# A change to a kernel

A Trainium2 kernel in Tile. Each change is traced through the code before it is run; then its result is given, and at the end why.

## The inputs

From the reference program:

~~~python
D_MODEL = 1024
BATCH = 1
SEQ = 512
DEPTH = 1
DEC_BATCH = 8
DEC_SEQ = 4
PAST_LEN = 1024
PAGE_SIZE = 128
A_HEADS = 8
A_HEAD_DIM = 64
A_WIDTH = A_HEADS * A_HEAD_DIM
B_HEADS = 4
B_KEY_DIM = 128
B_VAL_DIM = 128
B_KEY_WIDTH = B_HEADS * B_KEY_DIM
B_WIDTH = B_HEADS * B_VAL_DIM
MIX_WIDTH = A_WIDTH + B_WIDTH
PROJ_SPLITS = (A_WIDTH, A_WIDTH, A_WIDTH, B_KEY_WIDTH, B_KEY_WIDTH, B_WIDTH, B_WIDTH)
IN_WIDTH = 3 * A_WIDTH + 2 * B_KEY_WIDTH + 2 * B_WIDTH
MOBA_BLOCK = 256
MOBA_TOPK = 3
Q_CHUNK = 64
HG_CHUNK = 16
N_BUCKETS = 32
REL_MAX_DIST = 4096
D_FF = 2816
NORM_EPS = 1e-6
NEG_INF = -1e30
kernel_name = 'hymba_moba_hgrn2_macaron_step'
_drawn_inputs = setup_inputs
def setup_inputs(seed: int = 0) -> dict:
    key = jax.random.key(seed)
    ks = jax.random.split(key, 24)
    n_pages = PAST_LEN // PAGE_SIZE
    n_used = DEC_BATCH * n_pages
    n_phys = n_used + n_used // 4
    def nrm(k, shape, scale):
        return scale * jax.random.normal(k, shape, jnp.float32)
    def gain(k, shape):
        return 1.0 + 0.02 * jax.random.normal(k, shape, jnp.float32)
    page_table = jax.random.permutation(ks[5], n_phys)[:n_used].reshape(DEC_BATCH, n_pages).astype(jnp.int32)
    return {
        'x_prompt': nrm(ks[0], (BATCH, SEQ, D_MODEL), 1.0),
        'x_sample': nrm(ks[1], (DEC_BATCH, DEC_SEQ, D_MODEL), 1.0),
        'cache_k': nrm(ks[2], (DEPTH, n_phys, PAGE_SIZE, A_HEADS, A_HEAD_DIM), 1.0),
        'cache_v': nrm(ks[3], (DEPTH, n_phys, PAGE_SIZE, A_HEADS, A_HEAD_DIM), 1.0),
        'state_hgrn': nrm(ks[4], (DEPTH, DEC_BATCH, B_HEADS, B_KEY_DIM, B_VAL_DIM), 0.5),
        'page_table': page_table,
        'rel_bias_table': nrm(ks[6], (N_BUCKETS, A_HEADS), 0.5),
        'lb_logits': nrm(ks[7], (DEPTH + 1, B_KEY_WIDTH), 1.0),
        'ffn1_norm': gain(ks[8], (DEPTH, D_MODEL)),
        'ffn1_gate': nrm(ks[9], (DEPTH, D_MODEL, D_FF), D_MODEL ** -0.5),
        'ffn1_up': nrm(ks[10], (DEPTH, D_MODEL, D_FF), D_MODEL ** -0.5),
        'ffn1_down': nrm(ks[11], (DEPTH, D_FF, D_MODEL), D_FF ** -0.5),
        'mix_norm': gain(ks[12], (DEPTH, D_MODEL)),
        'w_in': nrm(ks[13], (DEPTH, D_MODEL, IN_WIDTH), D_MODEL ** -0.5),
        'q_norm': gain(ks[14], (DEPTH, A_HEAD_DIM)),
        'k_norm': gain(ks[15], (DEPTH, A_HEAD_DIM)),
        'hgrn_out_norm': gain(ks[16], (DEPTH, B_WIDTH)),
        'w_out': nrm(ks[17], (DEPTH, MIX_WIDTH, D_MODEL), MIX_WIDTH ** -0.5),
        'ffn2_norm': gain(ks[18], (DEPTH, D_MODEL)),
        'ffn2_gate': nrm(ks[19], (DEPTH, D_MODEL, D_FF), D_MODEL ** -0.5),
        'ffn2_up': nrm(ks[20], (DEPTH, D_MODEL, D_FF), D_MODEL ** -0.5),
        'ffn2_down': nrm(ks[21], (DEPTH, D_FF, D_MODEL), D_FF ** -0.5),
    }
def setup_inputs(seed=0):
    import zlib
    import numpy as np
    out = dict(_drawn_inputs(seed))
    spreads = {}
    factors = {'ffn1_norm': 6.325,
     'q_norm': 200.0,
     'k_norm': 26.833,
     'hgrn_out_norm': 159.987,
     'ffn2_norm': 26.22,
     'rel_bias_table': 57.36,
     'cache_k': 3.148,
     'cache_v': 3.152}
    for name, (base, spread) in spreads.items():
        noise = np.random.default_rng([zlib.crc32(name.encode()), seed]).standard_normal(out[name].shape)
        drawn = base * np.exp(spread * noise) if base else spread * noise
        out[name] = __import__('jax').numpy.asarray(drawn.astype(out[name].dtype))
    for name, factor in factors.items():
        out[name] = (out[name] * factor).astype(out[name].dtype)
    return out
~~~

## The kernel

This version passes the check below. Parts that the changes do not touch are left out, as marked.

~~~python
from contextlib import ExitStack, contextmanager
import numpy as np
import concourse.bacc as bacc
import concourse.bass as bass
import concourse.tile as tile
from concourse import mybir
from concourse.bass_utils import run_bass_kernel_spmd
F32 = mybir.dt.float32
F32R = mybir.dt.float32r
I32 = mybir.dt.int32
U8 = mybir.dt.uint8
AF = mybir.ActivationFunctionType
ALU = mybir.AluOpType
AX = mybir.AxisListType
PSUM = bass.MemoryType.PSUM
DRAM = bass.MemoryType.DRAM
D = 1024
KD = D // 128
SEQ = 512
DB = 8
DS = 4
NS = DB * DS
T = SEQ + NS
HT = T // 2
FF = 2816
NFF = FF // 128
FGROUPS = ((0, 8), (8, 8), (16, 6))
AW = 512
HEADS = 8
HD = 64
BH = 4
PAST = 1024
PAGE = 128
NPHYS = 80
EPS = 1e-6
NEG = -1e30
SCALE = HD ** -0.5
COLS = {"qa": 0, "ka": 512, "va": 1024, "qb": 1536, "fb": 2048, "ib": 2560, "gb": 3072}
BUCKET_STARTS = (16, 23, 32, 46, 64, 91, 128, 182, 256, 363, 512, 725, 1024)
RLEN = 1155
RTOP = 1027
RWIN = 639
MAGIC = 1597463007.0
NZ = 4
OVER = 0.0027
MANUAL = True
PRIO = {"head": 4, "prompt": 1, "rest": 2, "score": 0}
IN_ORDER = [(n, int(j)) for n, j in (x.split(":") for x in (
# ... lines 49 to 78 left out
class Engine:
    BASE = {"dve": 0.07, "act": 0.1, "pool": 0.15}
    ELEM = {"dve": 1.04e-3, "act": 0.83e-3, "pool": 2.0e-3}
    def __init__(self, order, part, real):
        self.order, self.part, self.real = order, part, real
    @staticmethod
    def tensors(args, kw):
        for x in list(args) + list(kw.values()):
            t = getattr(x, "tensor", x)
            if hasattr(t, "name") and hasattr(x, "shape"):
                yield t.name
    @staticmethod
    def free(ap):
        n = 1
        for d in ap.shape[1:]:
            n *= d
        return n
    def __getattr__(self, op):
        real = getattr(self.real, op)
        def call(*args, **kw):
            r = real(*args, **kw)
            names = list(self.tensors(args, kw))
            if op == "dma_start":
                self.order.dma(self.part, 4 * args[1].shape[0] * self.free(args[1]), names)
            elif op == "indirect_dma_start":
                self.order.dma(self.part, 4 * args[0].shape[0] * self.free(args[0]),
                               names + [args[3].ap.tensor.name], 1.0)
            else:
                self.order.spend(self.part, self.cost(op, args, kw), names, op)
            return r
# ... lines 109 to 124 left out
class Order:
    def __init__(self):
        self.free = dict.fromkeys(("pe", "dve", "act", "pool", "sp", "dma"), 0.0)
        self.written, self.touched, self.slots = {}, {}, {}
        self.t = 0.0
        self.count = 0
        self.chains = []
    def arrival(self, tile):
        self.t = max(self.t, self.written.get(tile.tensor.name, 0.0))
    def born(self, pool, tag, bufs, name):
        q = self.slots.setdefault((id(pool), tag), [])
        if len(q) == bufs:
            old = q.pop(0)
            self.written[name] = self.touched[name] = self.touched.get(old, 0.0)
        q.append(name)
    def start(self, part, names):
        s = self.free[part]
        for i, n in enumerate(names):
            t = self.touched.get(n, 0.0) if i == 0 else self.written.get(n, 0.0)
            s = max(s, t + 0.1)
        return s
    def spend(self, part, cost, names, op):
        if part == "pe":
            s = self.free[part]
            for n in names[1:]:
                s = max(s, self.written.get(n, 0.0) + 0.1)
            if names[0] not in self.open:
                s = max(s, self.touched.get(names[0], 0.0) + 0.1)
            self.open = {names[0]}
# ... lines 154 to 163 left out
    def dma(self, part, size, names, cost=0.06):
        s = self.start(part, names)
        self.free[part] = s + cost
        e = max(self.free["dma"], s + cost + 1.5) + size / 330e3
        self.free["dma"] = e
        for n in names:
            self.touched[n] = max(e, self.touched.get(n, 0.0))
        self.written[names[0]] = e + 0.3
    def spawn(self, gen, prio=0):
        self.count += 1
        c = {"gen": gen, "ready": self.t, "prio": prio, "wait": None, "n": self.count}
        self.chains.append(c)
    def step(self, c):
        self.t = c["ready"]
        try:
            c["wait"] = next(c["gen"])
        except StopIteration:
            self.chains.remove(c)
        c["ready"] = self.t
    def run(self, backbone):
        wait, done = None, False
        def able(c):
            return c["wait"] is None or c["wait"]()
        while not done or self.chains:
            now = self.free["pe"]
            ready = [c for c in self.chains if able(c)]
            due = [c for c in ready if c["ready"] <= now]
            if due:
                self.step(min(due, key=lambda c: (c["prio"], c["n"])))
            elif not done and (wait is None or wait()):
                self.t = 0.0
                try:
                    wait = next(backbone)
                except StopIteration:
                    done = True
            else:
                assert ready, "every chain waits for another"
                c = min(ready, key=lambda c: c["ready"])
                self.free["pe"] = max(now, c["ready"])
                self.step(c)
class Core:
    def __init__(self, nc, order):
        self.tensor = Engine(order, "pe", nc.tensor)
        self.vector = Engine(order, "dve", nc.vector)
        self.scalar = Engine(order, "act", nc.scalar)
        self.gpsimd = Engine(order, "pool", nc.gpsimd)
        self.sync = Engine(order, "sp", nc.sync)
        self.allow_non_contiguous_dma = nc.allow_non_contiguous_dma
class Build:
    def __init__(self, tc, a, o, ctx):
        self.tc, self.a, self.o, self.ctx = tc, a, o, ctx
        self.order = Order()
        self.nc = Core(tc.nc, self.order)
        self.n = self.nmm = self.nsm = 0
        self.px_kind = None
    def tl(self, pool, shape, tag, dt=F32, bufs=1):
        self.n += 1
        t = pool.tile(list(shape), dt, name=f"{tag}_{self.n}", tag=tag, bufs=bufs)
        self.order.born(pool, tag, bufs, t.name)
        return t
    def mm2(self):
        self.nmm += 1
        pool = self.px if self.px_kind == "mm" and self.nmm % 2 else self.ps
        return self.tl(pool, [128, 2, 512], "mm")
    def sm(self):
        self.nsm += 1
        if self.px_kind == "sm" and self.nsm % 3 == 0:
            return self.tl(self.px, [128, 512], "sm", bufs=2)
        return self.tl(self.ps, [128, 512], "sm", bufs=4)
    @contextmanager
    def psum_rest(self, kind):
        with self.tc.tile_pool(name="psum_" + kind, bufs=1, space=PSUM) as self.px:
            self.px_kind = kind
            yield
            self.px_kind = None
    @staticmethod
    def halves(x):
        return x.rearrange("p (h t) -> p h t", h=2)
    @staticmethod
    def tiles(x):
        return x.rearrange("p (i c) -> p i c", i=4)
    def weight_blocks(self):
        a, out = self.a, []
        def block(m, r0, nk, c0):
            out.append((m[r0:r0 + 128 * nk, c0:c0 + 128], nk))
        def ffn(p):
            for g0, ng in FGROUPS:
                for f in range(g0, g0 + ng):
                    block(a[p + "_gate"][0], 0, KD, 128 * f)
                    block(a[p + "_up"][0], 0, KD, 128 * f)
                for m in range(KD):
                    block(a[p + "_down"][0], 128 * g0, ng, 128 * m)
        ffn("ffn1")
        for n, j in IN_ORDER:
            block(a["w_in"][0], 0, KD, COLS[n] + 128 * j)
        for m in range(KD):
            block(a["w_out"][0], 0, KD, 128 * m)
        ffn("ffn2")
        return out
    def w_dma(self):
        if self.w_loaded < len(self.blocks):
            src, nk = self.blocks[self.w_loaded]
            raw = self.tl(self.wp, [128, 8, 128], "raw", bufs=2)
            self.nc.sync.dma_start(raw[:, :nk], src.rearrange("(k p) m -> p k m", p=128))
            self.w_raw.append((raw, nk))
            self.w_loaded += 1
    def w_split(self):
        if self.w_raw:
            nc = self.nc
            raw, nk = self.w_raw.pop(0)
            hi = self.tl(self.wp, [128, 8, 128], "whi", F32R, bufs=2)
            lo = self.tl(self.wp, [128, 8, 128], "wlo", F32R, bufs=2)
            nc.scalar.copy(hi[:, :nk], raw[:, :nk])
            nc.vector.tensor_tensor(lo[:, :nk], raw[:, :nk], hi[:, :nk].bitcast(F32), op=ALU.subtract)
            self.w_ready.append((hi, lo))
    def first_weights(self):
        nc = self.nc
        src, nk = self.blocks[self.w_loaded]
        self.w_loaded += 1
        raw = self.tl(self.wp, [128, 8, 128], "raw", bufs=2)
        hi = self.tl(self.wp, [128, 8, 128], "whi", F32R, bufs=2)
        lo = self.tl(self.wp, [128, 8, 128], "wlo", F32R, bufs=2)
        parts = [slice(i, i + nk // 2) for i in (0, nk // 2)]
        def load(i):
            nc.sync.dma_start(raw[:, parts[i]], src.rearrange("(k p) m -> p k m", p=128)[:, parts[i]])
        def split(i):
            k = parts[i]
            nc.scalar.copy(hi[:, k], raw[:, k])
            nc.vector.tensor_tensor(lo[:, k], raw[:, k], hi[:, k].bitcast(F32), op=ALU.subtract)
        return (hi, lo), load, split
    def next_w(self):
        if not self.w_ready:
            self.w_split()
            self.w_dma()
        w = self.w_ready.pop(0)
        if not self.w_ready:
            self.w_split()
        if len(self.w_raw) < 2:
            self.w_dma()
        return w
    def gemm_unit(self, ps, w, k, x, first, last):
        nc = self.nc
        (hi, lo), (xh, xl) = w, x
        for i, (ww, xx) in enumerate(((hi, xh), (hi, xl), (lo, xh))):
            for h in range(2):
                nc.tensor.matmul(ps[:, h, :HT], ww[:, k], xx[:, h * HT:(h + 1) * HT],
                                 start=first and i == 0, stop=last and i == 2)
    def gemm(self, ps, x, nk, order=None):
        w = self.next_w()
        ks = order or range(nk)
        for n, k in enumerate(ks):
            self.gemm_unit(ps, w, k, x[k], n == 0, n == nk - 1)
            yield
    def split_x(self, src, k, scale, pool=None):
        nc = self.nc
        hi = self.tl(pool or self.xp, [128, T], f"xh{k}", F32R)
        lo = self.tl(pool or self.xp, [128, T], f"xl{k}", F32R)
        if scale is None:
            nc.scalar.copy(hi, src)
            nc.vector.tensor_tensor(lo, src, hi.bitcast(F32), op=ALU.subtract)
        else:
            nc.scalar.activation(hi, src, AF.Identity, scale=scale)
            nc.vector.scalar_tensor_tensor(lo, src, scale, hi.bitcast(F32), op0=ALU.mult, op1=ALU.subtract)
        return hi, lo
    def rsqrt(self, src, scale, n, tag):
        nc = self.nc
        v = self.tl(self.sp, [128, n], "v_" + tag)
        nc.vector.tensor_scalar(v, src, scale, EPS, op0=ALU.mult, op1=ALU.add)
        yi = self.tl(self.sp, [128, n], "y_" + tag, I32, bufs=2)
        t = self.tl(self.sp, [128, n], "t_" + tag)
        nc.vector.tensor_scalar(yi, v.bitcast(I32), 1, None, op0=ALU.logical_shift_right)
        nc.vector.tensor_scalar(yi, yi, -1.0, MAGIC, op0=ALU.mult, op1=ALU.add)
        y = yi.bitcast(F32)
        for _ in range(3):
            nc.vector.tensor_tensor(t, y, y, op=ALU.mult)
# ... lines 339 to 342 left out
    def norm_add(self, m, x):
        nc = self.nc
        if m == 0:
            self.sq = self.tl(self.sp, [128, T], "sqsum")
            nc.scalar.activation(self.sq, x, AF.Square)
        else:
            s = self.tl(self.sp, [128, T], "sq1", bufs=2)
            nc.scalar.activation(s, x, AF.Square)
            (nc.vector if m == KD - 1 else nc.gpsimd).tensor_tensor(self.sq, self.sq, s, op=ALU.add)
    def norm(self):
# ... lines 353 to 355 left out
        pa, pb = self.sm(), self.sm()
        for i, t0 in enumerate(self.TOK0):
            p = pa[:, 128 * i:128 * i + 128] if i < 4 else pb[:, :128]
            nc.tensor.matmul(p, self.sq[:, t0:t0 + 128], self.ones, start=True, stop=True)
        v = self.tl(self.sp, [128, 5], "nv")
        nc.vector.tensor_copy(v[:, :4], self.tiles(pa)[:, :, 0])
# ... lines 362 to 365 left out
        for i in range(5):
            p = pa[:, 128 * i:128 * i + 128] if i < 4 else pb[:, :128]
            nc.tensor.matmul(p, r[:, i:i + 1].to_broadcast([128, 128]), self.ident, start=True, stop=True)
        R = self.tl(self.sp, [128, T], "R")
        nc.vector.tensor_copy(R[:, :SEQ], pa)
        nc.scalar.copy(R[:, SEQ:], pb[:, 96:128])
        self.R = R
    def have_R(self):
        return self.R is not None
    def hidden(self, pool, i, pg):
        nc = self.nc
# ... lines 377 to 381 left out
        def then(pu):
            h = self.tl(pool, [128, T], "t_h", bufs=2)
            nc.vector.tensor_tensor(self.halves(h), pu[:, :, :HT], self.halves(s), op=ALU.mult)
            hi = self.tl(pool, [128, T], f"hh{i}", F32R)
            lo = self.tl(pool, [128, T], f"hl{i}", F32R)
            nc.scalar.copy(hi, h)
            nc.vector.tensor_tensor(lo, h, hi.bitcast(F32), op=ALU.subtract)
            return hi, lo
        return then
    def ffn(self, pool, x, xg, done, first=None):
        nc = self.nc
        for g0, ng in FGROUPS:
            hs = []
            late = []
            for f in range(g0, g0 + ng):
                if f == 0 and first:
                    for tag, p in zip(("t_s", "t_h"), first):
                        d = self.tl(pool, [128, T], tag, bufs=2)
                        nc.scalar.copy(self.halves(d), p[:, :, :HT])
                        late.append(self.halves(d))
                    continue
                pg = self.mm2()
                yield from self.gemm(pg, xg, KD)
                if late or self.R is None:
                    pu = self.mm2()
                    yield from self.gemm(pu, xg, KD)
                    yield self.have_R
                    if late:
# ... lines 410 to 413 left out
                then = self.hidden(pool, f - g0, pg)
                pu = self.mm2()
                yield from self.gemm(pu, xg, KD)
                hs.append(then(pu))
            for m in range(KD):
                pd = self.mm2()
                yield from self.gemm(pd, hs, ng)
                nc.vector.scalar_tensor_tensor(self.halves(x[m]), pd[:, :, :HT], 0.5, self.halves(x[m]),
                                               op0=ALU.mult, op1=ALU.add)
                if g0 + ng == NFF:
                    done(m)
    def setup(self):
        nc, a, ctx, tc = self.nc, self.a, self.ctx, self.tc
        self.cp = ctx.enter_context(tc.tile_pool(name="const", bufs=1))
        self.sp = ctx.enter_context(tc.tile_pool(name="small", bufs=1))
        self.wp = ctx.enter_context(tc.tile_pool(name="weights", bufs=1))
        self.xp = ctx.enter_context(tc.tile_pool(name="xg", bufs=1))
        self.ps = ctx.enter_context(tc.tile_pool(name="psum", bufs=1, space=PSUM))
        self.dp = ctx.enter_context(tc.tile_pool(name="scratch", bufs=1, space=DRAM))
        fc = self.cp.tile([128, 142], F32, name="fc")
# ... lines 434 to 438 left out
        self.ones = self.cp.tile([128, 128], F32, name="ones")
        nc.vector.memset(self.ones, 1.0)
        self.gains = self.cp.tile([128, 3, KD], F32, name="gains")
    def small(self, rp):
        nc, a = self.nc, self.a
        loads = []
        def load(dst, src):
            loads.append((dst, src))
        self.lm = self.cp.tile([128, 7, 64], U8, name="lm")
        self.lmi = rp.tile([128, 7, 64], I32, name="lmi")
        load(self.lmi, a["lmask"].rearrange("p (l c) -> p l c", l=7))
        self.qkg = self.cp.tile([128, 2], F32, name="qkg")
        for i, n in enumerate(("k_norm", "q_norm")):
            for h in range(2):
                load(self.qkg[64 * h:64 * h + 64, i:i + 1], a[n].rearrange("l d -> d l"))
        self.gkrow = self.cp.tile([128, 2, HD], F32, name="gkrow")
# ... lines 455 to 457 left out
        self.hgain = self.cp.tile([128, BH], F32, name="hgain")
        load(self.hgain, a["hgrn_out_norm"].rearrange("l (h v) -> v (l h)", h=BH))
        self.lbl = self.cp.tile([128, 2, BH], F32, name="lbl")
        for i in range(2):
            load(self.lbl[:, i], a["lb_logits"][i].rearrange("(h k) -> k h", h=BH))
        self.pt = self.cp.tile([128, DB], I32, name="pt")
# ... lines 464 to 467 left out
        self.ic = self.cp.tile([128, 5], I32, name="ic")
        load(self.ic, a["iconst"])
        self.tab = rp.tile([33, HEADS], F32, name="tab")
        nc.gpsimd.memset(self.tab[32:33], NEG)
        load(self.tab[:32], a["rel_bias_table"])
        self.oh = rp.tile([33, RLEN], F32, name="oh")
        load(self.oh, a["onehot"])
        self.rs = rp.tile([HEADS, RLEN], F32, name="rsb")
        for dst, src in loads:
            self.order.t = self.order.free["pe"] + 4.0
            yield
            with nc.allow_non_contiguous_dma(reason="small vectors laid over partitions"):
                nc.sync.dma_start(dst, src)
        self.order.t = self.order.free["pe"] + 10.0
        yield
        self.small_setup()
    def small_setup(self):
# ... lines 485 to 487 left out
        mx = self.cp.tile([128, BH], F32, name="lbmax")
# ... lines 489 to 494 left out
        fs = self.cp.tile([128, 3, BH], F32, name="fscale")
# ... lines 496 to 499 left out
        self.idx = self.cp.tile([128, DB, 4], I32, name="idx")
# ... lines 501 to 503 left out
        for c0 in range(0, RLEN, 512):
            n = min(512, RLEN - c0)
            p = self.sm()
            nc.tensor.matmul(p[:HEADS, :n], self.tab, self.oh[:, c0:c0 + n], start=True, stop=True)
            nc.vector.tensor_copy(self.rs[:, c0:c0 + n], p[:HEADS, :n])
        rd = self.dp.tile([HEADS, RLEN], F32, name="rbias")
        nc.sync.dma_start(rd, self.rs)
        self.rp = self.dp.tile([HEADS, 128, RWIN], F32, name="rprompt")
        nc.sync.dma_start(self.rp, bass.AP(tensor=rd.tensor, offset=rd.offset + RLEN - RWIN,
                                           ap=[[RLEN, HEADS], [0, 128], [1, RWIN]]))
        self.rq = self.dp.tile([HEADS, DS, RLEN], F32, name="rsample")
        nc.sync.dma_start(self.rq, bass.AP(tensor=rd.tensor, offset=rd.offset,
                                           ap=[[RLEN, HEADS], [0, DS], [1, RLEN]]))
    def load_x(self, p, x):
        nc, a = self.nc, self.a
        gr = p.tile([3 * KD, 128], F32, name="grow")
        for i, n in enumerate(("ffn1_norm", "mix_norm", "ffn2_norm")):
            nc.scalar.dma_start(gr[KD * i:KD * i + KD], a[n].rearrange("l (k p) -> (l k) p", p=128))
        s = p.tile([NS, D], F32, name="xins")
        nc.scalar.dma_start(s, a["x_sample"].rearrange("b t d -> (b t) d"))
        xin = p.tile([128, 4, D], F32, name="xin")
        src = a["x_prompt"][0].rearrange("(i p) d -> p i d", p=128)
        def load(c, n):
            nc.sync.dma_start(xin[:, :, c:c + n], src[:, :, c:c + n])
        self.blocks = self.weight_blocks()
        self.w_loaded, self.w_raw, self.w_ready = 0, [], []
        w = [self.first_weights() for _ in range(2)]
        load(0, 128)
# ... lines 532 to 543 left out
        def turn(k):
            if k < KD:
                turned[k] = ps = self.sm()
                for i in range(4):
                    nc.tensor.transpose(ps[:, 128 * i:128 * i + 128], xin[:, i, 128 * k:128 * k + 128], self.ident)
        def take(k):
            if k % 2:
                nc.vector.tensor_copy(x[k][:, :SEQ], turned[k])
            else:
                nc.scalar.copy(x[k][:, :SEQ], turned[k])
            xg.append(self.split_x(x[k], k, self.gains[:, 0, k:k + 1]))
        turn(0)
        pss = self.sm()
        for k in range(KD):
            nc.tensor.transpose(pss[:, NS * k:NS * k + NS], s[:, 128 * k:128 * k + 128], self.ident[:NS, :NS])
        xs = p.tile([128, KD, NS], F32, name="xs")
        nc.vector.tensor_copy(xs, pss[:, :KD * NS].rearrange("p (k t) -> p k t", k=KD))
        for k in range(KD):
            nc.gpsimd.tensor_copy(x[k][:, SEQ:], xs[:, k])
        turn(1)
        w[0][2](0)
        take(0)
        ps = [self.mm2(), self.mm2()]
        LAG = 3
        for n in range(KD + LAG):
            turn(n + 2)
            if n == 1:
                w[0][2](1)
            if n + 1 < KD:
                take(n + 1)
            if n == 1:
                w[1][2](0)
            if n == 2:
                w[1][2](1)
            if n < KD:
                self.norm_add(n, x[n])
            for m in range(2):
                k = n - LAG * m
                if 0 <= k < KD:
                    self.gemm_unit(ps[m], w[m][0], k, xg[k], k == 0, k == KD - 1)
                if n == 4 and m == 0:
                    self.w_dma()
                    self.w_dma()
                if n == KD - 1 and m == 0:
                    self.w_split()
        self.w_split()
        self.w_dma()
        self.w_dma()
        return xg, ps
    def ffn1(self, xspill):
        nc = self.nc
        with self.tc.tile_pool(name="ffn1", bufs=1) as pool, self.tc.tile_pool(name="relb", bufs=1) as rp, \
                self.psum_rest("mm"):
            x = [pool.tile([128, T], F32, name=f"x{k}") for k in range(KD)]
            with self.tc.tile_pool(name="xin", bufs=1) as p:
                xg, first = self.load_x(p, x)
            self.order.spawn(self.norm())
            self.R = None
            self.order.spawn(self.small(rp))
            out = []
            def done(m):
                out.append(self.split_x(x[m], m, self.gains[:, 1, m:m + 1]))
                self.norm_add(m, x[m])
                nc.sync.dma_start(xspill[m], x[m])
            yield from self.ffn(pool, x, xg, done, first)
        self.R = None
        self.order.spawn(self.norm())
        self.xg = out
    def project(self, pool, tag, scale=None, bufs=1):
        nc = self.nc
        ps = self.mm2()
        yield from self.gemm(ps, self.xg, KD)
        yield self.have_R
        z = self.tl(pool, [128, T], tag, bufs=bufs)
        if scale is None:
            nc.vector.tensor_tensor(self.halves(z), ps[:, :, :HT], self.halves(self.R), op=ALU.mult)
        else:
            nc.vector.scalar_tensor_tensor(self.halves(z), ps[:, :, :HT], scale, self.halves(self.R),
                                           op0=ALU.mult, op1=ALU.mult)
        return z
    def to_tokens(self, z, dst, dst_s, eng=None):
        nc = self.nc
        ps, p2 = self.sm(), self.sm()
        for i in range(4):
            nc.tensor.transpose(ps[:, 128 * i:128 * i + 128], z[:, 128 * i:128 * i + 128], self.ident)
        nc.tensor.transpose(p2[:NS, :128], z[:, SEQ:], self.ident)
        nc.scalar.copy(dst, self.tiles(ps))
        nc.vector.tensor_copy(dst_s, p2[:NS, :128])
    def pair_qk(self, j, zk, zq):
        nc, mp = self.nc, self.mp
        yield
        p1, p2, p3 = self.sm(), self.sm(), self.sm()
# ... lines 636 to 665 left out
        for h in range(2):
            nc.tensor.matmul(p3[64 * h:64 * h + 64, :NS], r[96:128, 18 + h:19 + h].to_broadcast([NS, 64]),
                             self.ident[96:128, 96:128], start=True, stop=True)
        kn = self.tl(mp, [128, SEQ], "kn", bufs=2)
        nc.scalar.activation(kn, p1, AF.Identity, scale=self.qkg[:, 0:1])
# ... lines 671 to 684 left out
    def pair_v(self, j, z):
        nc, mp = self.nc, self.mp
        yield
        vt = self.tl(mp, [128, 4, 128], "vt", bufs=2)
        self.to_tokens(z, vt, self.vs[:, 128 * j:128 * j + 128])
        nc.sync.dma_start(self.o["v_prompt"][0, 0].rearrange("(i p) h d -> p i (h d)", p=128)
                          [:, :, 128 * j:128 * j + 128], vt)
        self.vts[j] = vt
        self.nv += 1
        self.z_free += 1
        if self.nv == 4:
            nc.sync.dma_start(self.o["v_sample"][0].rearrange("b t h d -> (b t) (h d)"), self.vs)
    def bias_load(self, j):
        for hh in range(2):
            B = self.tl(self.mp, [128, 512], f"bias{hh}", bufs=self.NBIAS)
            self.nc.sync.dma_start(B, bass.AP(tensor=self.rp.tensor,
                                              offset=self.rp.offset + (2 * j + hh) * 128 * RWIN + 127,
                                              ap=[[RWIN - 1, 128], [1, 512]]))
            self.bias[2 * j + hh] = B
    def prompt_tile(self, j, i):
        nc, mp = self.nc, self.mp
        kn, qn, rq = self.pair[j]
        vt = self.vts[j]
        n = 128 * (i + 1)
        yield lambda: self.ntile[j] >= i - 1
        s, P = [], []
        for hh in range(2):
            hs = slice(64 * hh, 64 * hh + 64)
            ps = self.sm()
            nc.tensor.matmul(ps[:, :n], qn[hs, 128 * i:128 * i + 128], kn[hs, :n], start=True, stop=True)
            x = self.tl(mp, [128, 512], f"sc{hh}", bufs=2)
            nc.vector.scalar_tensor_tensor(x[:, :n], ps[:, :n], rq[:, 2 * i + hh:2 * i + hh + 1],
                                           self.bias[2 * j + hh][:, 384 - 128 * i:512], op0=ALU.mult, op1=ALU.add)
            st = self.tl(mp, [128, 3], f"st{hh}", bufs=2)
            nc.vector.tensor_reduce(st[:, 0:1], x[:, :n], axis=AX.X, op=ALU.max, negate=True)
            nc.scalar.activation(x[:, :n], x[:, :n], AF.Exp, bias=st[:, 0:1], accum_out=st[:, 1:2])
            nc.vector.reciprocal(st[:, 2:3], st[:, 1:2])
# ... lines 722 to 743 left out
    def prompt_pair(self, j):
        yield lambda: self.nqk > j and self.nv > j and self.done_prompt >= j
        for i in range(4):
            self.order.spawn(self.prompt_tile(j, i), PRIO["prompt"])
        yield lambda: self.ntile[j] == 4
        if j + self.NBIAS < 4:
            self.bias_load(j + self.NBIAS)
        self.done_prompt += 1
    def sample_setup(self):
        nc, mp = self.nc, self.mp
        self.KS = mp.tile([128, 4, NS], F32, name="KS")
        self.QB = mp.tile([128, DB * 32 + 24], F32, name="QB")
        nc.gpsimd.memset(self.QB, 0.0)
        self.vs = mp.tile([NS, 512], F32, name="vs")
        self.AS = mp.tile([128, 4, NS], F32, name="AS")
        sb = mp.tile([128, PAST + DS], F32, name="sbias")
# ... lines 760 to 770 left out
    def gather(self, src, b, q, tag, bufs):
        t = self.tl(self.mp, [128, 1024], tag, bufs=bufs)
        rows = src[0].rearrange("n (r s) h d -> (n r) (s h d)", s=2)
        self.nc.gpsimd.indirect_dma_start(t, None, rows,
                                          bass.IndirectOffsetOnAxis(ap=self.idx[:, b, q:q + 1], axis=0))
        return t.rearrange("p (s c) -> p s c", s=2)
    def load_k(self, b, q):
        self.kq[b, q] = self.gather(self.a["cache_k"], b, q, "K", self.NK)
    def load_v(self, b, q):
        self.vq[b, q] = self.gather(self.a["cache_v"], b, q, "V", self.NV)
    @staticmethod
    def ahead(b, q, n):
        x = 4 * b + q + n
        return (x // 4, x % 4) if x < 4 * DB else None
    def sample_scores(self, b):
        nc, mp = self.nc, self.mp
        SC = self.tl(mp, [128, PAST + NS], "SC", bufs=2)
        G = self.tl(mp, [128, 5, 4], "G", bufs=2)
        for q in range(4):
            K = self.kq.pop((b, q))
            self.order.arrival(K)
            yield
            KT = self.tl(mp, [128, 4, 2, 128], "KT", bufs=self.NKT)
            for jp in range(2):
# ... lines 795 to 801 left out
                nc.scalar.copy(dst, ps)
            nx = self.ahead(b, q, self.NK)
            if nx:
                self.load_k(*nx)
            yield
            S = self.sm()[:, :256]
            for j in range(4):
                nc.tensor.matmul(S[32 * j:32 * j + 32], self.QB[:, 32 * b + 8 * j:32 * b + 8 * j + 32],
                                 KT[:, j].rearrange("p a b -> p (a b)"), start=True, stop=True)
            nc.vector.scalar_tensor_tensor(SC[:, 256 * q:256 * q + 256], S, SCALE,
                                           self.sbias[:, 256 * q:256 * q + 256], op0=ALU.mult, op1=ALU.add)
            nc.vector.tensor_reduce(G[:, q], S.rearrange("p (i n q) -> p n i q", i=2, n=4), axis=AX.XY, op=ALU.add)
        own = self.sm()
        for j in range(4):
            nc.tensor.matmul(own[32 * j:32 * j + 32, :DS], self.QB[:, 32 * b + 8 * j:32 * b + 8 * j + 32],
                             self.KS[:, j, DS * b:DS * b + DS], start=True, stop=True)
        nc.gpsimd.memset(SC[:, PAST:], NEG)
        oc = slice(PAST + DS * b, PAST + DS * b + DS)
        nc.vector.scalar_tensor_tensor(SC[:, oc], own[:, :DS], SCALE, self.sbias[:, PAST:], op0=ALU.mult, op1=ALU.add)
        self.scored[b] = (SC, G)
    def sample_rest(self, b):
        nc, mp = self.nc, self.mp
        SC, G = self.scored.pop(b)
# ... lines 825 to 836 left out
        nc.vector.tensor_reduce(bm[:, 4:5], SC[:, oc], axis=AX.X, op=ALU.max)
        nc.vector.tensor_reduce(nm, bm, axis=AX.X, op=ALU.max, negate=True)
        nc.vector.tensor_scalar(eb, pen, nm, None, op0=ALU.add)
        for n in range(4):
# ... lines 841 to 843 left out
        PT = self.tl(mp, [128, 8 * 32 + 24], "PT")
        nc.gpsimd.memset(PT[:, 256:], 0.0)
        PO = self.tl(mp, [NS, 32 + 24], "PO")
# ... lines 847 to 854 left out
        ps = self.sm()
# ... lines 856 to 864 left out
        for q in range(4):
# ... lines 866 to 868 left out
            V = self.vq.pop((b, q))
            for i in range(2):
                ii = 2 * q + i
                for j in range(4):
                    nc.tensor.matmul(o[32 * j:32 * j + 32, :128], PT[:, 32 * ii + 8 * j:32 * ii + 8 * j + 32],
                                     V[:, i, 128 * j:128 * j + 128], start=ii == 0, stop=False)
            nx = self.ahead(b, q, self.NV)
            if nx:
                self.load_v(*nx)
        for j in range(4):
            nc.tensor.matmul(o[32 * j:32 * j + 32, :128], PO[:, 8 * j:8 * j + 32],
                             self.vs[:, 128 * j:128 * j + 128], start=False, stop=True)
        ob = self.tl(mp, [128, 128], "ob")
        nc.vector.tensor_scalar(ob, o[:, :128], rs, None, op0=ALU.mult)
# ... lines 883 to 890 left out
    def first_gathers(self):
        yield lambda: self.nqk >= 3
        for i in range(self.NK):
            self.load_k(i // 4, i % 4)
        yield lambda: self.nqk == 4
        for i in range(self.NV):
            self.load_v(i // 4, i % 4)
    def samples_scores(self):
        yield lambda: self.nqk == 4
        for b in range(DB):
            if b >= 2:
                yield lambda b=b: self.soft_done >= b - 1
            yield from self.sample_scores(b)
            yield
    def samples_rest(self):
        for b in range(DB):
            yield lambda b=b: b in self.scored and self.nv == 4
            yield from self.sample_rest(b)
            yield
    def hgrn_head(self, h, zf, zq, zi):
        nc, mp, a = self.nc, self.mp, self.a
# ... lines 912 to 922 left out
        V = self.tl(mp, [128, 4, 128], "hV")
# ... lines 924 to 929 left out
        def lr(x, n, w):
            v = x[:, :n].rearrange("p (m two w) -> p m two w", two=2, w=w)
            return v[:, :, 0], v[:, :, 1]
        def prepare(lv):
            w = 1 << lv
            n = T if lv < 2 else SEQ
            if lv == 0:
                KH = k
            else:
                KH = self.tl(mp, [128, T], "hkh", bufs=2)
# ... lines 940 to 943 left out
            QH = self.tl(mp, [128, T // 2], "hqh", bufs=2)
# ... lines 945 to 952 left out
        at = self.tl(mp, [128, 4, 128], "at")
# ... lines 954 to 961 left out
        ps, p2 = self.sm(), self.sm()
        for i in range(4):
            nc.tensor.matmul(ps[:, 128 * i:128 * i + 128], k[:, 128 * i:128 * i + 128], q[:, 128 * i:128 * i + 128],
                             start=True, stop=True)
        nc.tensor.matmul(p2[:NS, :NS], k[:, SEQ:], q[:, SEQ:], start=True, stop=True)
        nc.vector.tensor_tensor(at, self.tiles(ps), self.ident[:, None, :].to_broadcast([128, 4, 128]), op=ALU.mult)
        nc.vector.tensor_tensor(ats[:, :NS], p2[:NS, :NS], self.ident[:NS, :NS], op=ALU.mult)
        b128 = self.tl(mp, [128, 2, 128], "b128")
        b256 = self.tl(mp, [128, 2, 2, 128], "hkt")
        for lv in range(9):
            w = 1 << lv
            KH, QH = hold
# ... lines 974 to 980 left out
            if lv < 7:
                for i in range(4):
                    nc.tensor.matmul(ps[:, 128 * i:128 * i + 128], KH[:, 128 * i:128 * i + 128],
                                     QH[:, 128 * (i // 2):128 * (i // 2) + 128], start=True, stop=True)
                if lv < 2:
                    p2 = self.sm()
                    nc.tensor.matmul(p2[:NS, :16], KH[:, SEQ:], QH[:, 256:272], start=True, stop=True)
                dst = at.rearrange("p i (m two w) -> p i m two w", two=2, w=w)[:, :, :, 1]
                msk = self.lm[:, lv, None, :].to_broadcast([128, 4, 64]).rearrange("p i (m w) -> p i m w", w=w)
# ... lines 990 to 997 left out
            elif lv == 7:
                for i in range(2):
                    nc.tensor.matmul(ps[:, 128 * i:128 * i + 128], KH[:, 256 * i:256 * i + 128],
                                     QH[:, 128 * i:128 * i + 128], start=True, stop=True)
                nc.scalar.copy(b128, ps[:, :256].rearrange("p (i c) -> p i c", i=2))
            else:
                for i in range(2):
                    nc.tensor.matmul(ps[:, 256 * i:256 * i + 256], KH[:, 128 * i:128 * i + 128], QH[:, :256],
                                     start=True, stop=True)
                nc.scalar.copy(b256, ps.rearrange("p (i j c) -> p i j c", i=2, j=2))
            yield
# ... lines 1009 to 1018 left out
        for i in range(4):
# ... lines 1020 to 1022 left out
            if i >= 2:
                terms += [(b256[:, s, i - 2], V[:, s]) for s in range(2)]
            for n, (aa, vv) in enumerate(terms):
                nc.tensor.matmul(po[:, 128 * i:128 * i + 128], aa, vv, start=n == 0, stop=n == len(terms) - 1)
        ot = self.tl(mp, [128, 4, 128], "ot")
        ms = self.tl(mp, [128, 6], "ms")
# ... lines 1029 to 1043 left out
        ps = self.sm()
# ... lines 1045 to 1049 left out
        for g in range(2):
# ... lines 1051 to 1064 left out
                x = p2[:, :256].rearrange("p (b x) -> p b x", b=DB)[:, :, :DS]
                if h in self.rec_set:
                    nc.vector.scalar_tensor_tensor(rec[:, :SEQ], p1, gn, rec[:, :SEQ], op0=ALU.mult, op1=ALU.mult)
                    nc.vector.scalar_tensor_tensor(rs, x, gn, rs, op0=ALU.mult, op1=ALU.mult)
                else:
                    nc.scalar.activation(rec[:, :SEQ], p1, AF.Identity, scale=gn)
                    nc.vector.tensor_scalar(rs, x, gn, None, op0=ALU.mult)
                self.rec_set.add(h)
                self.recd.add(h)
            ps = self.sm()
            nc.tensor.matmul(ps, kts, vm.rearrange("p b v -> p (b v)"), start=True, stop=True)
            nc.vector.tensor_tensor(s, s, ps.rearrange("p (b v) -> p b v", b=4), op=ALU.add)
            nc.sync.dma_start(self.o["state_sample"][0, 4 * g:4 * g + 4, h].rearrange("b k v -> k b v"), s)
        self.heads_done = h + 1
    def gate(self, j, z):
        nc = self.nc
        first = j not in self.rec_set
        t = self.rec[j] if first else self.tl(self.sp, [128, T], "sq1", bufs=2)
        nc.scalar.activation(t, z, AF.Tanh)
        nc.vector.scalar_tensor_tensor(t, t, 1.0, z, op0=ALU.add, op1=ALU.mult)
        if not first:
            nc.vector.tensor_tensor(self.rec[j], self.rec[j], t, op=ALU.mult)
        self.rec_set.add(j)
        self.gated.add(j)
    def heads(self):
        for h in range(BH):
            yield lambda h=h: h in self.zs
            yield from self.hgrn_head(h, *self.zs.pop(h))
            yield
    def split_mixed(self, parts):
        nc = self.nc
        for ready, k in parts:
            yield ready
            if k < 4:
                nc.vector.tensor_copy(self.attn[k][:, SEQ:], self.AS[:, k])
            self.mixed[k] = self.split_x(self.attn[k] if k < 4 else self.rec[k - 4], k, None)
    NBIAS, NK, NV, NKT = 1, 3, 3, 1
    def mix(self):
        nc = self.nc
        with self.tc.tile_pool(name="mix", bufs=1) as mp, self.psum_rest("sm"):
            self.mp = mp
            self.attn = [mp.tile([128, T], F32, name=f"attn{j}") for j in range(4)]
            self.rec = [mp.tile([128, T], F32, name=f"rec{j}") for j in range(4)]
            self.pair, self.vts, self.bias, self.kq, self.vq = {}, {}, {}, {}, {}
            self.scored, self.zs = {}, {}
            self.ntile = [0] * 4
            self.nqk = self.nv = self.done_prompt = self.soft_done = self.rest_done = 0
            self.heads_done = 0
            self.rec_set, self.gated, self.recd = set(), set(), set()
            self.z_used, self.z_free = 0, 0
            self.sample_setup()
            for j in range(self.NBIAS):
                self.bias_load(j)
            spawn = self.order.spawn
            for j in range(4):
                spawn(self.prompt_pair(j), 1)
            spawn(self.first_gathers(), 0)
            spawn(self.heads(), PRIO["head"])
            spawn(self.samples_rest(), PRIO["rest"])
            spawn(self.samples_scores(), PRIO["score"])
            zp = {}
            for n, j in IN_ORDER:
                if n == "gb":
                    yield lambda: self.z_used - self.z_free < NZ
                    z = yield from self.project(mp, "z", 0.5, bufs=NZ)
                    self.z_used += 1
                    self.z_free += 1
                    self.gate(j, z)
                    continue
                if n in ("ka", "va"):
                    yield lambda j=j: j < 2 or self.done_prompt >= j - 1
                if n != "gb":
                    yield lambda: self.z_used - self.z_free < NZ
                z = yield from self.project(mp, "z", 0.5 if n in ("fb", "qb") else None, bufs=NZ)
                self.z_used += 1
                zp[n, j] = z
                if n == "qa":
                    c = self.order.spawn(self.pair_qk(j, zp["ka", j], z), 0)
                elif n == "va":
                    self.order.spawn(self.pair_v(j, z), 0)
                elif n == "ib":
                    self.zs[j] = (zp["fb", j], zp["qb", j], z)
            self.mixed = {}
            parts = [(lambda h=h: h in self.gated and h in self.recd, 4 + h) for h in range(3)]
            parts += [(lambda: self.rest_done == DB and self.done_prompt == 4, j) for j in range(4)]
            parts += [(lambda: 3 in self.gated and 3 in self.recd, 7)]
            self.order.spawn(self.split_mixed(parts), 1)
            self.wo = self.mm2()
            w = self.next_w()
            for i, (_, k) in enumerate(parts):
                yield lambda i=i: len(self.mixed) > i
                self.gemm_unit(self.wo, w, k, self.mixed[k], i == 0, i == KD - 1)
                yield
            yield lambda: self.heads_done == BH
            self.mix_order = [k for _, k in parts]
    def ffn2(self, xspill):
        nc = self.nc
        with self.tc.tile_pool(name="ffn2", bufs=1) as pool, self.psum_rest("mm"):
            x = [pool.tile([128, T], F32, name=f"y{k}") for k in range(KD)]
            for k in range(KD):
                nc.gpsimd.dma_start(x[k], xspill[k])
            xg = []
            for m in range(KD):
                if m == 0:
                    ps = self.wo
                else:
                    ps = self.mm2()
                    yield from self.gemm(ps, self.mixed, KD, self.mix_order)
                nc.vector.tensor_tensor(self.halves(x[m]), ps[:, :, :HT], self.halves(x[m]), op=ALU.add)
                xg.append(self.split_x(x[m], m, self.gains[:, 2, m:m + 1], pool))
                self.norm_add(m, x[m])
            self.R = None
            self.order.spawn(self.norm())
            out = self.o["y_prompt"][0].rearrange("(i p) d -> p i d", p=128)
            out_s = self.o["y_sample"].rearrange("b t d -> (b t) d")
            def store(m):
                yield
                y = self.tl(pool, [128, 4, 128], "yt", bufs=2)
                ys = self.tl(pool, [NS, 128], "ys", bufs=2)
                self.to_tokens(x[m], y, ys)
                nc.sync.dma_start(out[:, :, 128 * m:128 * m + 128], y)
                nc.sync.dma_start(out_s[:, 128 * m:128 * m + 128], ys)
                self.stored += 1
            self.stored = 0
            yield from self.ffn(pool, x, xg, lambda m: self.order.spawn(store(m)))
            yield lambda: self.stored == KD
    def run(self):
        self.setup()
        xspill = [self.dp.tile([128, T], F32, name=f"xs{k}") for k in range(KD)]
        def backbone():
            yield from self.ffn1(xspill)
            yield from self.mix()
            yield from self.ffn2(xspill)
        if MANUAL:
            with self.tc.manual_schedule():
                self.order.run(backbone())
        else:
            self.order.run(backbone())
OUTPUTS = {
    "y_prompt": (1, SEQ, D), "y_sample": (DB, DS, D),
    "k_prompt": (1, 1, SEQ, HEADS, HD), "v_prompt": (1, 1, SEQ, HEADS, HD),
    "state_prompt": (1, 1, BH, 128, 128),
    "k_sample": (1, DB, DS, HEADS, HD), "v_sample": (1, DB, DS, HEADS, HD),
    "state_sample": (1, DB, BH, 128, 128),
}
def kernel(**inputs):
# ... lines 1211 to 1214 left out
    a = {n: nc.dram_tensor(n, list(v.shape), mybir.dt.from_np(v.dtype), kind="ExternalInput").ap()
         for n, v in arrays.items()}
    o = {n: nc.dram_tensor(n, list(s), F32, kind="ExternalOutput").ap() for n, s in OUTPUTS.items()}
    with tile.TileContext(nc) as tc, ExitStack() as ctx:
        Build(tc, a, o, ctx).run()
    nc.finalize()
# ... lines 1221 to 1223 left out
~~~

## The check

Each version is built for the chip and then run in the instruction-level simulator with its race detector on. The run must end, and the outputs must be finite and agree with the reference within bounds. A version can fail by a data race, a semaphore race, a deadlock, NaN or inf, wrong values, a read of memory that it has not written, or a refusal by the build. The simulator fills memory that was never written with NaN and refuses most reads of bytes that still belong to an earlier tile. Tile gives a tile its slot at its first write; tiles of one tag take their slots in the order in which the code first writes them, while other ready work may be reordered; a deadlock over slots is found when the kernel is built. The race detector takes semaphore waits and drains, with what follows from them, as order. Queue order serves between TensorE's matmuls and transposes, except in the row-tile case below; on another engine it does not order a compute instruction's write after an earlier compute instruction's read, whatever the distance. It also counts as data races, when nothing orders them, two engines on one PSUM bank and 32-partition quadrant, reads included; two matmuls from different row tiles of one tiling mode into one bank and quadrant; and two Pool instructions in which different Q7 cores both read or both write the same 16 partitions, the cores being counted from each operand's start partition. A wait on an engine's compute instruction covers its earlier compute instructions. Most reads of SBUF or PSUM bytes last written under another tensor's name are refused, padding included.

## Change 1, to the kernel above

~~~diff
--- before.py
+++ after.py
@@ -1,4 +1,4 @@
-from contextlib import ExitStack, contextmanager
+from contextlib import ExitStack
 import numpy as np
 import concourse.bacc as bacc
 import concourse.bass as bass
@@ -214,28 +214,16 @@
         self.tc, self.a, self.o, self.ctx = tc, a, o, ctx
         self.order = Order()
         self.nc = Core(tc.nc, self.order)
-        self.n = self.nmm = self.nsm = 0
-        self.px_kind = None
+        self.n = 0
     def tl(self, pool, shape, tag, dt=F32, bufs=1):
         self.n += 1
         t = pool.tile(list(shape), dt, name=f"{tag}_{self.n}", tag=tag, bufs=bufs)
         self.order.born(pool, tag, bufs, t.name)
         return t
     def mm2(self):
-        self.nmm += 1
-        pool = self.px if self.px_kind == "mm" and self.nmm % 2 else self.ps
-        return self.tl(pool, [128, 2, 512], "mm")
+        return self.tl(self.ps, [128, 2, 512], "mm", bufs=2)
     def sm(self):
-        self.nsm += 1
-        if self.px_kind == "sm" and self.nsm % 3 == 0:
-            return self.tl(self.px, [128, 512], "sm", bufs=2)
         return self.tl(self.ps, [128, 512], "sm", bufs=4)
-    @contextmanager
-    def psum_rest(self, kind):
-        with self.tc.tile_pool(name="psum_" + kind, bufs=1, space=PSUM) as self.px:
-            self.px_kind = kind
-            yield
-            self.px_kind = None
     @staticmethod
     def halves(x):
         return x.rearrange("p (h t) -> p h t", h=2)
@@ -592,8 +580,7 @@
         return xg, ps
     def ffn1(self, xspill):
         nc = self.nc
-        with self.tc.tile_pool(name="ffn1", bufs=1) as pool, self.tc.tile_pool(name="relb", bufs=1) as rp, \
-                self.psum_rest("mm"):
+        with self.tc.tile_pool(name="ffn1", bufs=1) as pool, self.tc.tile_pool(name="relb", bufs=1) as rp:
             x = [pool.tile([128, T], F32, name=f"x{k}") for k in range(KD)]
             with self.tc.tile_pool(name="xin", bufs=1) as p:
                 xg, first = self.load_x(p, x)
@@ -1101,7 +1088,7 @@
     NBIAS, NK, NV, NKT = 1, 3, 3, 1
     def mix(self):
         nc = self.nc
-        with self.tc.tile_pool(name="mix", bufs=1) as mp, self.psum_rest("sm"):
+        with self.tc.tile_pool(name="mix", bufs=1) as mp:
             self.mp = mp
             self.attn = [mp.tile([128, T], F32, name=f"attn{j}") for j in range(4)]
             self.rec = [mp.tile([128, T], F32, name=f"rec{j}") for j in range(4)]
@@ -1149,24 +1136,31 @@
             parts += [(lambda: self.rest_done == DB and self.done_prompt == 4, j) for j in range(4)]
             parts += [(lambda: 3 in self.gated and 3 in self.recd, 7)]
             self.order.spawn(self.split_mixed(parts), 1)
-            self.wo = self.mm2()
-            w = self.next_w()
-            for i, (_, k) in enumerate(parts):
-                yield lambda i=i: len(self.mixed) > i
-                self.gemm_unit(self.wo, w, k, self.mixed[k], i == 0, i == KD - 1)
-                yield
+            self.wo = [(m, self.mm2(), self.next_w()) for m in range(2)]
+            LAG = 3
+            for n in range(KD + LAG):
+                for m, ps, w in self.wo:
+                    i = n - LAG * m
+                    if 0 <= i < KD:
+                        k = parts[i][1]
+                        yield lambda i=i: len(self.mixed) > i
+                        self.gemm_unit(ps, w, k, self.mixed[k], i == 0, i == KD - 1)
+                        yield
+                if n == KD - 1:
+                    self.w_split()
+                    self.w_dma()
             yield lambda: self.heads_done == BH
             self.mix_order = [k for _, k in parts]
     def ffn2(self, xspill):
         nc = self.nc
-        with self.tc.tile_pool(name="ffn2", bufs=1) as pool, self.psum_rest("mm"):
+        with self.tc.tile_pool(name="ffn2", bufs=1) as pool:
             x = [pool.tile([128, T], F32, name=f"y{k}") for k in range(KD)]
             for k in range(KD):
                 nc.gpsimd.dma_start(x[k], xspill[k])
             xg = []
             for m in range(KD):
-                if m == 0:
-                    ps = self.wo
+                if m < 2:
+                    ps = self.wo[m][1]
                 else:
                     ps = self.mm2()
                     yield from self.gemm(ps, self.mixed, KD, self.mix_order)
~~~

### Trace

**Step 1. The hunks in order.**
- The import of `contextmanager` goes.
- `nmm`, `nsm`, `px_kind` go; `n` stays.
- `mm2` takes tag `mm` from `self.ps` alone, now `bufs=2`. `sm` takes tag `sm` from `self.ps` alone, `bufs=4`. `psum_rest` goes.
- `ffn1`, `mix`, `ffn2` stop opening the extra PSUM pool.
- In `mix`, `self.wo` becomes a list of two entries, each with an `mm` tile and a weight pair. An 11-trip loop interleaves two accumulations with LAG 3. At n == 7 it calls `w_split` and `w_dma` (tags `whi`, `wlo`, `raw`, each with 2 slots).
- In `ffn2`, m = 0 and 1 take `self.wo[m][1]`; m from 2 on allocates and calls `gemm`.

**Step 2. Do the PSUM banks fit?**
`[128, 2, 512]` F32 is 4096 bytes per partition, 2 banks. Two of them make 4 banks; four `sm` tiles of 2048 bytes make 4 more. The sum is 8, all of PSUM. Before, it was 2 + 4 in `ps` plus 2 in `px`. No other PSUM pool is printed, and no printed line still names `px`. The space fits.

**Step 3. `mm` rotation in the FFNs.**
Before, tiles alternated between `px` and `ps`, one slot each; now they alternate over two slots of one tag. In `load_x`, `ps = [self.mm2(), self.mm2()]` fills both. `nc.scalar.copy(self.halves(d), p[:, :, :HT])` reads both before `pg = self.mm2()` needs a slot. The reuse distance is two in both versions, so nothing changes there. Lines 410 to 413 are left out, but the diff leaves them alone.

**Step 4. `mm` and `sm` in `mix`.**
`project` uses one `mm` tile at a time and reads it on VectorE. Two slots are more than the one it had. The two `wo` tiles are then allocated after the last projection. In `ffn2`, m = 2 needs the slot of `wo[0]`, whose last reader is the add of m = 0, issued earlier. That order is good.
`sm` drops from six slots to four here. Could a chain that holds an `sm` tile over a yield meet a writer that wants its slot? `o` in `sample_rest` and `ps` in parts of `hgrn_head` sit among left-out lines, so this cannot be settled from the print. It stays an open risk, not a finding.

**Step 5. New operands.**
`gemm_unit(ps, w, k, ...)` gets `w` as a `(hi, lo)` pair, and `ps[:, h, :HT]` with HT = 272 F32, 1088 bytes, in one bank. Each of the two `wo` tiles has its own banks, so interleaving does not put two open accumulation groups in one bank. The Trainium skill's PSUM page warns that a second `first_mm` in a bank and quadrant clears the first group's bits; separate banks keep clear of that. `start` is true only at i == 0 of each m, and `stop` at i == 7. These are sound.

**Step 6. State of the weight queue on entry.**
`load_x` takes blocks 0 and 1 by hand. At n == 4 two `w_dma` give raw = [2, 3]; at n == 7 `w_split` gives ready = [2]; after the loop another split gives ready = [2, 3], then raw = [4, 5]. Lines 532 to 543 are left out.
First `next_w`: pops 2, ready = [3], no split. Second: pops 3, ready is empty, so `w_split` makes 4; raw = [5], then `w_dma` gives [5, 6]. Third: pops 4, splits 5, raw = [6, 7]. The steady state after each call is one ready, two raw. Even a start with fewer raw blocks converges on one ready and at least one raw, so the hidden lines do not alter this. All weights of `w_out` and `ffn2` are still ahead, so the supply does not run out.

**Step 7. Two `next_w` calls in a row.**
Name the `w_out` blocks W0, W1, W2, W3. On entry ready = [W0], and the other slot of `whi` and `wlo` holds the last projection's weights, whose matmuls are all issued.
`self.wo = [(m, self.mm2(), self.next_w()) for m in range(2)]`:
- m = 0: pops W0; `if not self.w_ready: self.w_split()` writes W1 into the other slot. Slots now hold W0 and W1.
- m = 1: pops W1; ready is empty again, so `w_split` runs and allocates the `hi` and `lo` of W2. `nc.scalar.copy(hi[:, :nk], raw[:, :nk])` is W2's first write and needs a slot of `whi`.

Both slots belong to W0 and W1. Neither has been read yet: the first `gemm_unit` on W0 comes only inside the loop below. Before the change there was one `next_w`, so the only split was W1's, into a slot already finished with.

**Step 8. Can W2's write wait without harm?**
Its slot, W0's, is freed when W0's last reader is done: the matmuls of m = 0 for n = 0 to 7. Each needs `self.mixed[k]`, written by `split_x` with scale None: `nc.scalar.copy(hi, src)` on ScalarE. `split_mixed` has only just been spawned, and `spawn` does not step a chain, so all eight of these copies are issued after W2's copy. ScalarE is strict FIFO by the Trainium skill's PSUM page.
The circle: W2's copy waits for the release of W0; the release waits for the W0 matmuls; these wait for the `mixed` copies; those stand behind W2's copy on ScalarE.
Could the scheduler pull the copies ahead? `MANUAL = True` puts the run inside `manual_schedule()`, which keeps the written order as far as the name and `Order` show. Even for the first trip nothing is earlier on that queue.

**Step 9. The n == 7 split.**
At n == 7, W0's eighth unit and W1's fifth (i = 4) are issued. `self.w_split()` then writes W3 into the slot of W1, whose units i = 5, 6, 7 come at n = 8 to 10. This repeats the circle in a smaller form: the W3 write precedes W1's last readers. `load_x` has the same shape without harm, because its hand-made weights caused no split beforehand, and its split at n == 7 reused W[0]'s slot. Here `next_w` has already done that split, so the pattern is one block too far ahead.

**Step 10. Block order afterwards.**
ready would be [W2, W3], and m = 2 in `ffn2` would pop W2. The data would match; wrong values are not suggested.

**Step 11. Weighing.**
The PSUM budget closes at 8 banks and the new operands are legal. The fault is the third live weight pair in a two-slot tag, certain on every run since the list is built before any W0 matmul. The possible `sm` squeeze is second and unproved, and of the same kind. The forecast is a deadlock over slots, found when the kernel is built.

Verdict before the run: it deadlocks (chance of passing: 5 in 100).

### Result

The version deadlocked.

~~~text
DeadlockException: Deadlock detected!
Tile V_1388_9222 (needed by I-9225, InstDMACopy from kernel.py::99) is waiting for a slot of tag 'V' of pool 'mix' (bufs=3); all of that tag's slots are held by V_1316_8879, V_1317_8891, V_1342_9031.
Tile whi_1356_9089 (needed by I-9091, InstTensorCopy from kernel.py::99) is waiting for a slot of tag 'whi' of pool 'weights' (bufs=2); all of that tag's slots are held by whi_1307_8823, whi_1352_9082.
Tile raw_1358_9093 (needed by I-9094, InstDMACopy from kernel.py::99) is waiting for a slot of tag 'raw' of pool 'weights' (bufs=2); all of that tag's slots are held by raw_1309_8827, raw_1354_9086.
If the tiles on a line above must be live at the same time, raise bufs= for their tag or give some of them another tag.
  line 1212, in kernel: with tile.TileContext(nc) as tc, ExitStack() as ctx:
~~~

## Trying a fix

Steps 7 and 8 found it: whi_1356 is W2's split, and its slots belong to W0 (whi_1307) and W1 (whi_1352). raw_1358 waits for the same split to read raw_1309; the V line is likely a consequence. The repair must take W1 without next_w's eager split.

~~~diff
--- before.py
+++ after.py
@@ -1137,5 +1137,6 @@
             parts += [(lambda: 3 in self.gated and 3 in self.recd, 7)]
             self.order.spawn(self.split_mixed(parts), 1)
-            self.wo = [(m, self.mm2(), self.next_w()) for m in range(2)]
+            w = (self.next_w(), self.w_ready.pop(0))
+            self.wo = [(m, self.mm2(), w[m]) for m in range(2)]
             LAG = 3
             for n in range(KD + LAG):
~~~

One next_w splits W1 into the finished slot and leaves W1 ready and W2, W3 raw. The pop adds no write. The split at n == 7 then puts W2 into W0's slot, after W0's eighth unit, and W4 loads into W2's raw slot. At m = 2, W3 replaces W1, whose units are all issued. No space total changes. The four sm slots in mix could still hide a second deadlock, but the message lists no sm tile. Chance of passing: 87 in 100.

The patched version passed the check.

The run confirms that taking W1 without the second split removes the deadlock, and that nothing behind it fails the check; the patched version was not run on a chip. The patch cures the fault and keeps both interleaved accumulations and the single PSUM pool of two `mm` and four `sm` slots. W2's split and W4's load move from ahead of the loop to n == 7, and W3's split and W5's load from n == 7 to the `next_w()` at m = 2; after that call the queue stands as the change meant it to. The word "must" in the try is too strong: a third slot for `whi` and `wlo`, of the kind the message suggests, was not tried. The pass also answers the forecast's doubt about the four `sm` slots.

## Why change 1 failed

When every slot of a tag is held, the first write to a new tile of that tag waits until an earlier tile gives up its slot. Where `manual_schedule()` keeps the written order and the readers that free that slot need work queued behind the write on the same engine, the build finds a deadlock. The message supplies the full slots; the code's order supplies the circle. Before the change, a single `next_w()` stood there, and its split took only the finished projection's slot.

On a chip. The build stops while the instructions are being ordered, so no program exists and nothing reaches a chip.

The trace in hindsight. The forecast was right, and steps 7 and 8 decided it.

Step 9 is false in "This repeats the circle in a smaller form". The m = 0 unit at n = 7 waits for `len(self.mixed) > 7`, so all eight splits are issued before W3's copy, and W1's units i = 5, 6, 7 need no later one. A block through other chains there was not run. The patched version lacks that write: its n == 7 split puts W2 in W0's slot.

Step 8 took the meaning of `manual_schedule()` from its name and `Order`; the deadlock agrees. Step 4's doubt about four `sm` slots rested on left-out lines. The patched version keeps four and passes.

To carry over. When a change takes several prefetched weights before using the first, count the pairs popped and not yet used up plus those split ahead and not yet popped against the tag's `bufs`: here two and one, against two slots. If the count is higher, the last split has to wait; check whether the readers that free its slot need, directly or through other work, something queued behind that split on the same engine.
